# Two-layer state-space and stick-breaking attention forward pass over 512 tokens

A Trainium2 kernel in Tile, and a series of changes to it. Each change is traced through the code, then its result is given.

The kernel runs one forward pass for 512 tokens and 1024 features: a state-space block, a gated feed-forward stage, a stick-breaking attention block and a second feed-forward stage. Weights stream in the order of `PLAN` through the three-slot tags `raw`, `whi` and `wlo`; each is split into a rounded part and a remainder, and `product` sums three matmuls per weight tile into a PSUM bank. `manual_schedule` keeps the tensor engine in code order, so smaller work is placed among its products through `hooks`, with three `acc` and five `aux` banks. VectorE and ScalarE evacuate the banks into the 44 slots of tag `H` and into smaller tags, and a slot is released when all accesses to its tile are done. The decay values travel through the DRAM tile `rows`, which `load_rows` reads back broadcast over the partitions.

## The inputs

The reference program's inputs, by name, type and shape:

~~~text
x: float32 [1, 512, 1024]
p: float32 [2, 1, 512, 256]
attn_norm: float32 [2, 1024]
ffn_norm: float32 [2, 1024]
ple_norm: float32 [2, 1024]
ssm_in_proj: float32 [1, 1024, 5152]
ssm_conv_w: float32 [1, 4, 3072]
ssm_conv_b: float32 [1, 3072]
ssm_dt_bias: float32 [1, 32]
ssm_a_log: float32 [1, 32]
ssm_d: float32 [1, 32]
ssm_norm: float32 [1, 2048]
ssm_out_proj: float32 [1, 2048, 1024]
kv_norm: float32 [1024]
w_kv: float32 [1024, 2048]
w_q: float32 [1, 1024, 1024]
w_o: float32 [1, 1024, 1024]
ffn_up: float32 [2, 1024, 5632]
ffn_conv_w: float32 [2, 3, 5632]
ffn_conv_b: float32 [2, 5632]
ffn_down: float32 [2, 2816, 1024]
ple_gate: float32 [2, 1024, 1024]
ple_proj: float32 [2, 256, 1024]
final_norm: float32 [1024]
~~~

## The kernel

This version passes the check below.

~~~python
from contextlib import ExitStack, nullcontext
from functools import partial
import numpy as np
import concourse.bass as bass
import concourse.tile as tile
from concourse import mybir
from concourse._compat import with_exitstack
F32 = mybir.dt.float32
F32R = mybir.dt.float32r
AF = mybir.ActivationFunctionType
ALU = mybir.AluOpType
P = 128
T = 512
NCH = 4
KD = 8
NG = 4
NHEAD = 32
PRI = 60
MASKED = -(2.0 ** 100)
def _plan():
    def full(name, kt, ms):
        return [(name, k, m) for m in ms for k in range(kt)]
    o = full("in", 8, list(range(32, 40)) + [16, 17, 18, 19, 20])
    for q in range(11):
        o += full("in", 8, [q, 21 + q])
    o += full("in", 8, range(11, 16))
    o += [("out", k, m) for m in range(3) for k in range(8)]
    o += [("out", k, m) for m in range(3) for k in range(8, 12)] + full("out", 12, [3])
    o += [("out", k, m) for m in range(4) for k in range(12, 16)]
    o += full("out", 16, range(4, 8))
    for i in "01":
        o += full("up" + i, 8, [f for j in range(22) for f in (j, 22 + j)])
        o += full("dn" + i, 22, range(8))
        o += full("pp" + i, 2, range(8))
        o += full("pg" + i, 8, range(8))
        if i == "0":
            o += full("q", 8, [0]) + full("k", 8, [0]) + full("v", 8, [0])
            o += full("q", 8, [1])
            for p in range(8):
                if p < 7:
                    o += full("k", 8, [p + 1]) + full("v", 8, [p + 1])
                if p < 6:
                    o += full("q", 8, [p + 2])
            o += full("o", 6, range(3)) + [("o", 6, m) for m in range(3)] + full("o", 7, [3, 4, 5])
            o += [("o", 7, m) for m in range(6)] + full("o", 8, [6, 7])
    assert len(o) % 8 == 0
    return o
PLAN = _plan()
NUNIT = len(PLAN) // 8
PRM = {}
_o = 0
for _n, _w in (
    ("fn0", 8), ("pn0", 8), ("an1", 8), ("fn1", 8), ("pn1", 8), ("kvn", 8), ("fin", 8),
    ("scw", 96), ("scb", 24), ("fcw0", 132), ("fcb0", 44), ("fcw1", 132), ("fcb1", 44),
    ("snw", 16), ("dsk", 16), ("dtb", 32), ("alog", 32),
):
    PRM[_n] = (_o, _o + _w)
    _o += _w
NPRM = _o
class Weights:
    def __init__(self, nc, pool, src, ahead=2):
        self.nc, self.pool, self.src, self.ahead = nc, pool, src, ahead
        self.units, self.made, self.pos, self.gains = {}, 0, 0, {}
    def make(self, u, between=None):
        nc = self.nc
        raw = self.pool.tile([P, 8, P], F32, tag="raw", name="raw", bufs=3)
        cuts = 2 if u < 1 else 1
        parts = [slice(c * 8 // cuts, (c + 1) * 8 // cuts) for c in range(cuts)]
        for c, part in enumerate(parts):
            nc.sync.dma_start(
                out=raw[:, part].rearrange("p k m -> p (k m)"),
                in_=self.src[u][:, c * KD * P // cuts:(c + 1) * KD * P // cuts],
            )
            if between:
                between()
        name = PLAN[8 * u][0]
        if name in self.gains:
            nc.gpsimd.tensor_tensor(
                out=raw, in0=raw, in1=self.gains[name].unsqueeze(2).to_broadcast([P, 8, P]), op=ALU.mult
            )
        hi = self.pool.tile([P, 8, P], F32R, tag="whi", name="whi", bufs=3)
        lo = self.pool.tile([P, 8, P], F32R, tag="wlo", name="wlo", bufs=3)
        for c, part in enumerate(parts):
            e = nc.gpsimd if u == 0 and c else nc.vector
            nc.scalar.copy(out=hi[:, part], in_=raw[:, part])
            e.tensor_tensor(out=lo[:, part], in0=raw[:, part], in1=hi[:, part].bitcast(F32), op=ALU.subtract)
        self.units[u] = (hi, lo)
    def next(self, what):
        assert PLAN[self.pos] == what, (PLAN[self.pos], what)
        u, i = divmod(self.pos, 8)
        while self.made < min(NUNIT, u + 1 + self.ahead):
            self.make(self.made)
            self.made += 1
        self.pos += 1
        hi, lo = self.units[u]
        return hi[:, i], lo[:, i]
@with_exitstack
def tile_yoco(ctx: ExitStack, tc: tile.TileContext, xT, pT, prm, cst, csb, wdt, wts, out, dbg=None):
    nc = tc.nc
    V, G, A, PE = nc.vector, nc.gpsimd, nc.scalar, nc.tensor
    const = ctx.enter_context(tc.tile_pool(name="const", bufs=1))
    wp = ctx.enter_context(tc.tile_pool(name="wp", bufs=3))
    sb = ctx.enter_context(tc.tile_pool(name="sb", bufs=1))
    dram = ctx.enter_context(tc.tile_pool(name="dram", bufs=1, space=bass.MemoryType.DRAM))
    ps = ctx.enter_context(tc.tile_pool(name="ps", bufs=1, space=bass.MemoryType.PSUM))
    ctx.enter_context(tc.manual_schedule(engines={mybir.EngineType.PE}))
    def H(dt=F32, shape=(P, T), name="h"):
        return sb.tile(list(shape), dt, tag="H", name=name, bufs=44)
    def S(tag, bufs, dt=F32, name=None):
        return sb.tile([P, T], dt, tag=tag, name=name or tag, bufs=bufs)
    def acc_bank(name="acc"):
        return ps.tile([P, T], F32, tag="acc", name=name, bufs=3)
    def aux_bank(name="aux"):
        return ps.tile([P, T], F32, tag="aux", name=name, bufs=5)
    wg = const.tile([P, KD + KD * NHEAD], F32, name="wg")
    nc.sync.dma_start(out=wg, in_=wdt)
    ga, wd = wg[:, 0:KD], wg[:, KD:].rearrange("p (k m) -> p k m", k=KD)
    wdr = const.tile([P, KD, 2 * NHEAD], F32R, name="wdr")
    A.copy(out=wdr[:, :, 0:NHEAD], in_=wd)
    V.tensor_tensor(
        out=wdr[:, :, NHEAD:], in0=wd, in1=wdr[:, :, 0:NHEAD].bitcast(F32), op=ALU.subtract
    )
    xt, xl = [], iter(range(KD))
    def load_x():
        for _ in range(KD // 2):
            x_k = sb.tile([P, T], F32, tag="X", name="x_k", bufs=8)
            nc.sync.dma_start(out=x_k, in_=xT[:, next(xl)])
            xt.append(x_k)
    wt = Weights(nc, wp, wts)
    wt.make(0, load_x)
    wt.made = 1
    pm = const.tile([P, NPRM], F32, name="pm")
    ct = const.tile([P, 288], F32, name="ct")
    ident, tri, id2 = ct[:, 0:128], ct[:, 128:256], ct[:, 256:288]
    onesr = const.tile([P, P], F32R, name="onesr")
    ones = onesr.bitcast(F32)
    mhalf = const.tile([P, 4], F32, name="mhalf")
    G.memset(mhalf, -0.5)
    def par(n):
        return pm[:, PRM[n][0]:PRM[n][1]]
    hi_act = [None]
    def split(src, gain=None, hi_eng="a", lo_eng="v", hi=None, lo=None):
        hi = hi or H(F32R, name="hi")
        lo = lo or H(F32R, name="lo")
        if gain is None:
            (A.copy if hi_eng == "a" else V.tensor_copy)(out=hi, in_=src)
            (V if lo_eng == "v" else G).tensor_tensor(out=lo, in0=src, in1=hi.bitcast(F32), op=ALU.subtract)
        else:
            if hi_eng == "a":
                hi_act[0] = A.activation(out=hi, in_=src, func=AF.Identity, scale=gain)
            else:
                V.tensor_scalar(out=hi, in0=src, scalar1=gain, scalar2=None, op0=ALU.mult)
            V.scalar_tensor_tensor(
                out=lo, in0=src, scalar=gain, in1=hi.bitcast(F32), op0=ALU.mult, op1=ALU.subtract
            )
        return hi, lo
    def product(acc, name, m, ks, rhs, start=True, stop=True, hooks=None):
        ks = list(ks)
        for n, k in enumerate(ks):
            if hooks and n in hooks:
                hooks[n]()
            wh, wl = wt.next((name, k, m))
            xh, xl = rhs[k]
            PE.matmul(acc, lhsT=wl, rhs=xh, start=start and n == 0, stop=False)
            PE.matmul(acc, lhsT=wh, rhs=xl, start=False, stop=False)
            PE.matmul(acc, lhsT=wh, rhs=xh, start=False, stop=stop and n == len(ks) - 1)
    class Norm:
        def __init__(self, n, eps, kt, late=False):
            self.n, self.eps, self.kt, self.k, self.r = n, eps, kt, 0, None
            self.late, self.acc = late, S("acc_sq", 1)
        def add(self, src, cuts=1):
            last = self.k == self.kt - 1
            t = self.acc if self.k == 0 else S("sq", 2)
            for c in range(cuts):
                cs = slice(c * T // cuts, (c + 1) * T // cuts)
                A.activation(out=t[:, cs], in_=src[:, cs], func=AF.Square)
            self.sq = t
            if self.k and not (last and self.late):
                G.tensor_tensor(out=self.acc, in0=self.acc, in1=t, op=ALU.add)
            self.k += 1
        def sums(self):
            pt = aux_bank("nsum")
            for n, a in enumerate([self.acc, self.sq] if self.late else [self.acc]):
                for c in range(NCH):
                    PE.matmul(
                        pt[:, c:c + 1], lhsT=a[:, c * P:(c + 1) * P], rhs=ones[:, 0:1],
                        start=n == 0 and c == 0, stop=n == int(self.late) and c == NCH - 1, skip_group_check=True,
                    )
            with tc.high_priority(offset=100):
                self.scales(pt)
        def scales(self, pt):
            ms = const.tile([P, NCH], F32, tag="ms", name="ms", bufs=2)
            V.tensor_scalar(
                out=ms, in0=pt[:, 0:NCH], scalar1=1.0 / self.n, scalar2=self.eps, op0=ALU.mult, op1=ALU.add
            )
            G.tensor_tensor(out=ms, in0=ms, in1=mhalf, op=ALU.pow)
            cut = [slice(c * P, (c + 1) * P) for c in range(NCH)]
            if self.late:
                self.dg = [S("dg", 2)]
                for c, cs in enumerate(cut):
                    if c % 2:
                        A.activation(out=self.dg[0][:, cs], in_=ident, func=AF.Identity, scale=ms[:, c:c + 1])
                    else:
                        V.tensor_scalar(
                            out=self.dg[0][:, cs], in0=ident, scalar1=ms[:, c:c + 1], scalar2=None, op0=ALU.mult
                        )
                return
            hi, lo = self.dg = S("dg", 2, F32R), S("dg", 2, F32R)
            for c, cs in enumerate(cut):
                V.tensor_scalar(out=hi[:, cs], in0=ident, scalar1=ms[:, c:c + 1], scalar2=None, op0=ALU.mult)
                V.scalar_tensor_tensor(
                    out=lo[:, cs], in0=ident, scalar=ms[:, c:c + 1], in1=hi[:, cs].bitcast(F32),
                    op0=ALU.mult, op1=ALU.subtract,
                )
        def spread(self):
            self.pr = aux_bank("nspr")
            for n, a in enumerate(self.dg):
                PE.matmul(
                    self.pr, lhsT=ones if self.late else onesr, rhs=a, start=n == 0, stop=n == len(self.dg) - 1
                )
            self.r = S("r", 2)
            A.copy(out=self.r, in_=self.pr)
    def residual(k, acc, norm, gain):
        V.tensor_tensor(out=xt[k], in0=acc, in1=xt[k], op=ALU.add)
        r = split(xt[k], gain)
        norm.add(xt[k])
        return r
    LO = [slice(0, 64), slice(64, 128)]
    n0 = Norm(1024, 1e-6, KD)
    xg = []
    for k in range(KD):
        xg.append(split(xt[k], ga[:, k:k + 1], hi_eng="va"[k % 2]))
    last_hi = hi_act[0]
    dt_ps = aux_bank()
    b0 = acc_bank()
    for k in range(KD):
        for i in range(2):
            PE.matmul(
                dt_ps[0:64], lhsT=wdr[:, k], rhs=xg[k][i], start=k == 0 and i == 0, stop=k == KD - 1 and i == 1,
            )
        product(b0, "in", 32, [k], xg, start=k == 0, stop=k == KD - 1)
    for k in range(KD):
        with tc.issue_after(last_hi.ins) if k > 2 else nullcontext():
            n0.add(xt[k])
    nc.sync.dma_start(out=ct, in_=cst)
    nc.sync.dma_start(out=pm, in_=prm)
    V.tensor_scalar(out=onesr, in0=ident, scalar1=0.0, scalar2=1.0, op0=ALU.mult, op1=ALU.add)
    for a in (par("scw"), par("scb")):
        V.tensor_scalar(out=a, in0=a, scalar1=0.5, scalar2=None, op0=ALU.mult)
    for i in "01":
        cw = par("fcw" + i).rearrange("p (j two k) -> p j two k", two=2, k=3)[:, :, 0]
        cb = par("fcb" + i).rearrange("p (j two) -> p j two", two=2)[:, :, 0]
        V.tensor_scalar(out=cw, in0=cw, scalar1=0.5, scalar2=None, op0=ALU.mult)
        V.tensor_scalar(out=cb, in0=cb, scalar1=0.5, scalar2=None, op0=ALU.mult)
    def conv(acc, r, w, b, taps, f):
        t = S("t", 2)
        V.tensor_tensor(out=t, in0=acc, in1=r, op=ALU.mult)
        c = S("c", 3)
        A.activation(
            out=c, in_=t, func=AF.Identity, scale=w[:, f * taps + taps - 1:f * taps + taps], bias=b[:, f:f + 1]
        )
        for s in range(1, taps):
            i = f * taps + taps - 1 - s
            V.scalar_tensor_tensor(
                out=c[:, s:], in0=t[:, :T - s], scalar=w[:, i:i + 1], in1=c[:, s:], op0=ALU.mult, op1=ALU.add
            )
        return c
    def xbc_ps(f, hooks=None):
        acc = acc_bank()
        product(acc, "in", 16 + f, range(KD), xg, hooks=hooks)
        return acc
    def xbc(f, acc=None):
        acc = acc or xbc_ps(f)
        with tc.high_priority(offset=PRI):
            return silu_conv(f, acc)
    def silu_conv(f, acc):
        c = conv(acc, n0.r, par("scw"), par("scb"), 4, f)
        th = S("th", 1)
        A.activation(out=th, in_=c, func=AF.Tanh)
        o = H(name="xbc") if f < 16 else sb.tile([P, T], F32, tag="X", name="bc", bufs=8)
        V.scalar_tensor_tensor(out=o, in0=th, scalar=1.0, in1=c, op0=ALU.add, op1=ALU.mult)
        return o
    b1 = xbc_ps(17)
    b2 = xbc_ps(18, hooks={0: n0.sums, 6: n0.spread})
    dtr = S("e", 3, name="dtr")
    with tc.high_priority(offset=200):
        V.tensor_tensor(out=dtr[0:64], in0=dt_ps[0:64], in1=n0.r[0:64], op=ALU.mult)
    bT = [xbc(16, b0), xbc(17, b1), xbc(18, b2)]
    tok = H(shape=(P, 4, P), name="tok")
    dt, acs, dst, esum = (tok[:, i] for i in range(4))
    tmp = S("d", 6, name="tmp").rearrange("p (i m) -> p i m", m=P)
    xd, u, sx, q_ = (tmp[:, i] for i in range(4))
    tm2 = S("d", 6, name="tm2").rearrange("p (i m) -> p i m", m=P)
    s2, mx, ea, adt = (tm2[:, i] for i in range(4))
    def dt_part1():
        pt = aux_bank()
        for c in range(NCH):
            PE.matmul(
                pt[:, c * 32:(c + 1) * 32], lhsT=dtr[0:64, c * P:(c + 1) * P], rhs=id2[0:64], start=True, stop=True
            )
        with tc.high_priority(offset=400):
            dt_chain(pt)
    def dt_chain(pt):
        V.tensor_tensor(
            out=xd.rearrange("p (c h) -> p c h", c=NCH), in0=pt[:, 0:P].rearrange("p (c h) -> p c h", c=NCH),
            in1=par("dtb").unsqueeze(1).to_broadcast([P, NCH, NHEAD]), op=ALU.add,
        )
        V.tensor_scalar(out=mx, in0=xd, scalar1=0.0, scalar2=None, op0=ALU.max)
        V.scalar_tensor_tensor(out=u, in0=mx, scalar=-2.0, in1=xd, op0=ALU.mult, op1=ALU.add)
        A.activation(out=u, in_=u, func=AF.Exp)
        V.tensor_scalar(out=sx, in0=u, scalar1=2.0, scalar2=None, op0=ALU.add)
        V.reciprocal(out=sx, in_=sx)
        V.tensor_tensor(out=sx, in0=sx, in1=u, op=ALU.mult)
        V.tensor_tensor(out=s2, in0=sx, in1=sx, op=ALU.mult)
        V.tensor_scalar(out=q_, in0=s2, scalar1=1.0 / 15, scalar2=None, op0=ALU.mult)
        for k in (13, 11, 9, 7, 5, 3):
            V.scalar_tensor_tensor(out=q_, in0=q_, scalar=1.0 / k, in1=s2, op0=ALU.add, op1=ALU.mult)
        V.scalar_tensor_tensor(out=q_, in0=q_, scalar=1.0, in1=sx, op0=ALU.add, op1=ALU.mult)
        V.scalar_tensor_tensor(out=dt, in0=q_, scalar=2.0, in1=mx, op0=ALU.mult, op1=ALU.add)
        A.activation(out=ea[:, 0:NHEAD], in_=par("alog"), func=AF.Exp)
        V.scalar_tensor_tensor(
            out=adt.rearrange("p (c h) -> p c h", c=NCH), in0=dt.rearrange("p (c h) -> p c h", c=NCH), scalar=-1.0,
            in1=ea[:, 0:NHEAD].unsqueeze(1).to_broadcast([P, NCH, NHEAD]), op0=ALU.mult, op1=ALU.mult,
        )
    def dt_part2():
        pa = aux_bank()
        PE.matmul(pa[:, 0:P], lhsT=tri, rhs=adt, start=True, stop=True)
        PE.matmul(pa[:, P:2 * P], lhsT=ones, rhs=adt, start=True, stop=True)
        V.tensor_copy(out=acs, in_=pa[:, 0:P])
        V.tensor_tensor(out=dst, in0=pa[:, P:2 * P], in1=acs, op=ALU.subtract)
        A.activation(out=dst, in_=dst, func=AF.Exp)
        A.activation(out=esum, in_=pa[:, P:2 * P], func=AF.Exp)
    rows = dram.tile([NHEAD, T], F32, name="rows")
    def dt_part3():
        pr = aux_bank()
        for c in range(NCH):
            PE.transpose(out=pr[0:NHEAD, c * P:(c + 1) * P], in_=acs[:, c * 32:(c + 1) * 32], identity=ident)
        rs = S("t", 2, name="rs")
        V.tensor_copy(out=rs[0:NHEAD], in_=pr[0:NHEAD])
        nc.sync.dma_start(out=rows, in_=rs[0:NHEAD])
    bT.append(xbc(19, xbc_ps(19, hooks={3: dt_part1})))
    cT = [xbc(20), xbc(21), xbc(22, xbc_ps(22, hooks={6: dt_part2})), xbc(23)]
    def heads(a, g):
        return lambda c: a[:, c * 32 + g * 8:c * 32 + g * 8 + 8].unsqueeze(2).to_broadcast([P, 8, 64])
    def v8(a):
        return a.rearrange("p (h d) -> p h d", h=8)
    xs = {}
    GRP, ROWS, PAIR = {}, {}, {}
    def grp_a(g):
        pcb = aux_bank("pcb")
        for c in range(NCH):
            cs = slice(c * P, (c + 1) * P)
            PE.matmul(pcb[:, cs], lhsT=bT[g][:, cs], rhs=cT[g][:, cs], start=True, stop=True)
        cb = H(name="cb")
        V.tensor_tensor(
            out=cb.rearrange("p (c l) -> p c l", c=NCH), in0=pcb.rearrange("p (c l) -> p c l", c=NCH),
            in1=tri.unsqueeze(1).to_broadcast([P, NCH, P]), op=ALU.mult,
        )
        pb = aux_bank("pb")
        for c in range(NCH - 1):
            PE.transpose(out=pb[:, c * P:(c + 1) * P], in_=bT[g][:, c * P:(c + 1) * P], identity=ident)
        btok = H(name="btok")
        A.copy(out=btok[:, 0:3 * P], in_=pb[:, 0:3 * P])
        GRP[g] = dict(cb=cb, btok=btok, xr=[], xrd=[], prev=[None])
    def grp_x(g, c):
        px = aux_bank("px")
        for j in range(4):
            PE.transpose(out=px[:, j * P:(j + 1) * P], in_=xs[4 * g + j][:, c * P:(c + 1) * P], identity=ident)
        x_c = H(name="xr")
        with tc.high_priority(offset=150):
            V.tensor_tensor(out=v8(x_c), in0=v8(px), in1=heads(dt, g)(c), op=ALU.mult)
            GRP[g]["xr"].append(x_c)
            if c < NCH - 1:
                xd_c = H(name="xrd")
                G.tensor_tensor(out=v8(xd_c), in0=v8(x_c), in1=heads(dst, g)(c), op=ALU.mult)
                GRP[g]["xrd"].append(xd_c)
    def grp_s(g, c):
        G_ = GRP[g]
        pst = aux_bank("pst")
        PE.matmul(pst, lhsT=G_["btok"][:, c * P:(c + 1) * P], rhs=G_["xrd"][c], start=True, stop=True)
        st = H(name="st")
        if c == 0:
            A.copy(out=st, in_=pst)
        else:
            G.tensor_tensor(out=v8(st), in0=v8(G_["prev"][c]), in1=heads(esum, g)(c), op=ALU.mult)
            V.tensor_tensor(out=st, in0=pst, in1=st, op=ALU.add)
        G_["prev"].append(st)
    def load_rows(q):
        ROWS[q] = []
        for h in (2 * q, 2 * q + 1):
            d = S("d", 6)
            nc.sync.dma_start(out=d, in_=rows[h:h + 1].to_broadcast([P, T]))
            ROWS[q].append(d)
    def pair_a(q):
        g, j = divmod(q, 4)
        cb = GRP[g]["cb"]
        mts = []
        e = S("e", 3)
        for i in range(2):
            h = 2 * q + i
            d = ROWS[q][i]
            A.activation(out=e[LO[i], P:], in_=d[LO[i], P:], func=AF.Exp)
            for c in range(NCH):
                cs = slice(c * P, (c + 1) * P)
                A.activation(
                    out=d[:, cs], in_=d[:, cs], func=AF.Relu, scale=-1.0, bias=acs[:, c * 32 + h:c * 32 + h + 1]
                )
            A.activation(out=d, in_=d, func=AF.Exp, scale=-1.0)
            (G if i else V).tensor_tensor(out=d, in0=d, in1=cb, op=ALU.mult)
            mts.append(d)
        PAIR[q] = (mts, e)
    def pair_b(q, sz):
        g, j = divmod(q, 4)
        mts, e = PAIR.pop(q)
        xr, prev = GRP[g]["xr"], GRP[g]["prev"]
        py = aux_bank("py")
        for c in range(NCH):
            for i in range(2):
                PE.matmul(
                    py[i * 64:(i + 1) * 64, c * P:(c + 1) * P], lhsT=xr[c][:, (2 * j + i) * 64:(2 * j + i + 1) * 64],
                    rhs=mts[i][:, c * P:(c + 1) * P], start=True, stop=True,
                )
        po = aux_bank("po")
        for c in range(1, NCH):
            cs = slice(c * P, (c + 1) * P)
            PE.matmul(po[:, cs], lhsT=prev[c][:, j * P:(j + 1) * P], rhs=cT[g][:, cs], start=True, stop=True)
        V.tensor_tensor(out=e[:, P:], in0=po[:, P:], in1=e[:, P:], op=ALU.mult)
        y = H(name="y")
        V.scalar_tensor_tensor(
            out=y, in0=xs[q], scalar=par("dsk")[:, q:q + 1], in1=py, op0=ALU.mult, op1=ALU.add
        )
        G.tensor_tensor(out=y[:, P:], in0=y[:, P:], in1=e[:, P:], op=ALU.add)
        V.scalar_tensor_tensor(out=y, in0=sz, scalar=0.5, in1=y, op0=ALU.mult, op1=ALU.mult)
        return y
    def z_tile(q, hooks=None):
        acc = acc_bank()
        product(acc, "in", q, range(KD), xg, hooks=hooks)
        t = S("t", 2)
        V.tensor_tensor(out=t, in0=acc, in1=n0.r, op=ALU.mult)
        th = S("th", 1)
        A.activation(out=th, in_=t, func=AF.Tanh, scale=0.5)
        o = H(name="sz")
        V.scalar_tensor_tensor(out=o, in0=th, scalar=1.0, in1=t, op0=ALU.add, op1=ALU.mult)
        return o
    gn = [None] * 16
    gts, gnorm = {}, {}
    def grp_norm(g):
        for j in range(4):
            f = 4 * g + j
            V.scalar_tensor_tensor(
                out=gts[f], in0=gts[f], scalar=par("snw")[:, f:f + 1], in1=gnorm[g].r, op0=ALU.mult, op1=ALU.mult
            )
            if dbg:
                dbg("g", f, gts[f])
            gn[f] = split(gts[f], hi=S("ot", 8, F32R) if f < 8 else None)
    for j in range(4):
        xs[j] = xbc(j, xbc_ps(j, hooks={0: dt_part3}) if j == 0 else None)
        if j == 1:
            load_rows(0)
            load_rows(1)
        if j == 2:
            grp_a(0)
    xs[4] = xbc(4)
    pair_a(0)
    szs = {}
    accs = []
    nrm = Norm(1024, 1e-6, KD)
    for q in range(16):
        g, j = divmod(q, 4)
        if j == 0:
            gnorm[g] = Norm(512, 1e-5, 4)
        if 0 < q < 15:
            load_rows(q + 1)
        hk = {1: gnorm[g - 1].sums, 7: gnorm[g - 1].spread} if j == 1 and g else None
        if j == 0:
            hk = {n: partial(grp_x, g, c) for c, n in enumerate((3, 4, 5, 6) if g else (4, 5, 6, 7))}
        if q < 11:
            szs[q] = z_tile(q, hooks=hk)
        elif q < 13:
            szs[2 * q - 11] = z_tile(2 * q - 11, hooks=hk)
        elif q == 13:
            szs[15] = z_tile(15, hooks=hk)
        else:
            accs.append(acc_bank())
            product(accs[-1], "out", q - 13, range(8), gn, stop=False)
        if j == 1 and g:
            grp_norm(g - 1)
        if q < 15:
            pair_a(q + 1)
        if j == 1 and g < 3:
            grp_a(g + 1)
        hx = {n: partial(grp_s, g, c) for c, n in enumerate((1, 3, 5) if g else (3, 5, 7))} if j == 0 else None
        if q < 11:
            xs[q + 5] = xbc(q + 5, xbc_ps(q + 5, hooks=hx))
        elif q < 13:
            szs[2 * q - 10] = z_tile(2 * q - 10, hooks=hx)
        gts[q] = pair_b(q, szs.pop(q))
        gnorm[g].add(gts[q])
        if q == 13:
            accs.append(acc_bank())
            product(accs[-1], "out", 0, range(8), gn, stop=False)
    for k in range(KD):
        xt[k] = sb.tile([P, T], F32, tag="X", name="x_k", bufs=8)
        nc.sync.dma_start(out=xt[k], in_=xT[:, k])
    product(accs[0], "out", 0, range(8, 12), gn, start=False, stop=False)
    product(accs[1], "out", 1, range(8, 12), gn, start=False, stop=False)
    product(accs[2], "out", 2, range(8, 12), gn, start=False, stop=False, hooks={0: gnorm[3].sums})
    accs.append(aux_bank("acc3"))
    product(accs[3], "out", 3, range(12), gn, stop=False, hooks={2: gnorm[3].spread})
    grp_norm(3)
    xg = []
    def res_out(m, acc):
        xg.append(residual(m, acc, nrm, par("fn0")[:, m:m + 1]))
        if dbg:
            dbg("x1", m, xt[m])
    for m in range(4):
        product(accs[m], "out", m, range(12, 16), gn, start=False)
        res_out(m, accs[m])
    for m in range(4, KD):
        acc = acc_bank()
        product(acc, "out", m, range(16), gn)
        res_out(m, acc)
    def layer_tail(i, xg, nrm, nrm_next, next_split):
        h, cs, wait = [], [], []
        def glu(acc, f):
            cs.append(conv(acc, nrm.r, par(f"fcw{i}"), par(f"fcb{i}"), 3, f))
            if f % 2:
                c0, c1 = cs[-2:]
                th = S("th", 1)
                A.activation(out=th, in_=c0, func=AF.Tanh)
                V.scalar_tensor_tensor(out=th, in0=th, scalar=1.0, in1=c0, op0=ALU.add, op1=ALU.mult)
                hf = S("d", 6, name="hf")
                G.tensor_tensor(out=hf, in0=th, in1=c1, op=ALU.mult)
                h.append(split(hf))
        for f in range(44):
            acc = acc_bank()
            m = f // 2 + 22 * (f % 2)
            product(acc, f"up{i}", m, range(KD), xg, hooks={0: {7: nrm.sums}, 1: {6: nrm.spread}}.get(f))
            wait.append((acc, f))
            if f >= 1:
                for a_ in wait:
                    glu(*a_)
                wait = []
        nrm = Norm(1024, 1e-6, KD)
        pk = []
        for k in range(2):
            p_k = S("e", 3, name="p_k") if k else S("t", 2, name="p_k")
            nc.sync.dma_start(out=p_k, in_=pT[i][:, k])
            hi, lo = S("d", 6, F32R, name="ph"), S("d", 6, F32R, name="pl")
            A.copy(out=hi, in_=p_k)
            V.tensor_tensor(out=lo, in0=p_k, in1=hi.bitcast(F32), op=ALU.subtract)
            pk.append((hi, lo))
        xg = []
        for m in range(KD):
            acc = acc_bank()
            product(acc, f"dn{i}", m, range(22), h)
            xg.append(residual(m, acc, nrm, par(f"pn{i}")[:, m:m + 1]))
            if dbg:
                dbg(f"xf{i}", m, xt[m])
        pp = []
        for m in range(KD):
            acc = acc_bank()
            product(acc, f"pp{i}", m, range(2), pk)
            pp_m = H(name="pp")
            A.copy(out=pp_m, in_=acc)
            pp.append(pp_m)
        nrm.sums()
        res = []
        for m in range(KD):
            acc = acc_bank()
            product(acc, f"pg{i}", m, range(KD), xg, hooks={6: nrm.spread} if m == 0 else None)
            t = S("t", 2)
            cuts = 1 if next_split or m < KD - 1 else 2
            for c in range(cuts):
                cs = slice(c * T // cuts, (c + 1) * T // cuts)
                V.tensor_tensor(out=t[:, cs], in0=acc[:, cs], in1=nrm.r[:, cs], op=ALU.mult)
                A.activation(out=t[:, cs], in_=t[:, cs], func=AF.Tanh, scale=0.5)
            for c in range(cuts):
                cs = slice(c * T // cuts, (c + 1) * T // cuts)
                V.scalar_tensor_tensor(
                    out=t[:, cs], in0=t[:, cs], scalar=1.0, in1=pp[m][:, cs], op0=ALU.add, op1=ALU.mult
                )
                V.scalar_tensor_tensor(
                    out=xt[m][:, cs], in0=t[:, cs], scalar=0.5, in1=xt[m][:, cs], op0=ALU.mult, op1=ALU.add
                )
            if next_split:
                res.append(split(xt[m]))
            nrm_next.add(xt[m], cuts)
            if not next_split:
                res.append(H(name="xo"))
                A.activation(out=res[m], in_=xt[m], func=AF.Identity, scale=par("fin")[:, m:m + 1])
            if dbg:
                dbg(f"xp{i}", m, xt[m])
        return res
    n_kv = Norm(1024, 1e-6, KD)
    wt.gains = {"q": par("an1"), "k": par("kvn"), "v": par("kvn")}
    xg = layer_tail(0, xg, nrm, n_kv, True)
    cbt = S("d", 6, name="cbt")
    nc.sync.dma_start(out=cbt, in_=csb)
    cr = H(F32R, name="cr")
    A.copy(out=cr, in_=cbt)
    ntri, nones, mask = cr[:, 0:128], cr[:, 128:256], cr[:, 256:512]
    identr = const.tile([P, P], F32R, name="identr")
    A.copy(out=identr, in_=ident)
    qs, ks, vs = {}, {}, {}
    def proj(name, m, hooks=None):
        acc = acc_bank()
        product(acc, name, m, range(KD), xg, hooks=hooks)
        return acc
    def q_split(p, acc):
        t = S("t", 2)
        V.scalar_tensor_tensor(out=t, in0=acc, scalar=0.125, in1=n_kv.r, op0=ALU.mult, op1=ALU.mult)
        qs[p] = []
        for i in range(2):
            me, ot = LO[i], LO[1 - i]
            qh, ql = H(F32R, name="qh"), H(F32R, name="ql")
            V.tensor_copy(out=qh[me], in_=t[me])
            V.tensor_copy(out=qh[ot], in_=t[me])
            V.tensor_tensor(out=ql[me], in0=t[me], in1=qh[me].bitcast(F32), op=ALU.subtract)
            V.tensor_copy(out=ql[ot], in_=ql[me].bitcast(F32))
            qs[p].append((qh, ql))
    def k_split(p, acc):
        t = S("t", 2)
        V.tensor_tensor(out=t, in0=acc, in1=n_kv.r, op=ALU.mult)
        ks[p] = []
        for i in range(2):
            me, ot = LO[i], LO[1 - i]
            kk = H(F32R, name="kk")
            V.tensor_copy(out=kk[me], in_=t[me])
            V.tensor_tensor(out=kk[ot], in0=t[me], in1=kk[me].bitcast(F32), op=ALU.subtract)
            ks[p].append(kk)
    def v_evac(p, acc):
        t = S("t", 2, name="v")
        V.tensor_tensor(out=t, in0=acc, in1=n_kv.r, op=ALU.mult)
        vs[p] = t
    def v_split(p):
        t = vs[p]
        pv = acc_bank("pv")
        for c in range(NCH):
            PE.transpose(out=pv[:, c * P:(c + 1) * P], in_=t[:, c * P:(c + 1) * P], identity=ident)
        pv4 = pv.rearrange("p (c i d) -> p c i d", c=NCH, i=2)
        vs[p] = []
        for i in range(2):
            vv = H(F32R, shape=(P, NCH, 2, 64), name="vv")
            A.copy(out=vv[:, :, 0], in_=pv4[:, :, i])
            V.tensor_tensor(out=vv[:, :, 1], in0=pv4[:, :, i], in1=vv[:, :, 0].bitcast(F32), op=ALU.subtract)
            vs[p].append(vv)
    PARTS = [[(0, 2, 0), (1, 2, 256)], [(0, 3, 0), (0, 1, 128)], [(1, 3, 0), (1, 1, 128)], [(0, 0, 0)], [(1, 0, 0)]]
    def scores(p, parts):
        z = aux_bank("z")
        for n, (i, b, c0) in enumerate(parts):
            w = T - b * P
            for m in range(2):
                PE.matmul(
                    z[:, c0:c0 + w], lhsT=ks[p][i][:, b * P:(b + 1) * P], rhs=qs[p][i][m][:, b * P:],
                    start=n == 0 and m == 0, stop=False, skip_group_check=True,
                )
        cols = [c0 for _, _, c0 in parts]
        if len(cols) == 1:
            PE.matmul(z[:, 0:P], lhsT=identr, rhs=mask[:, 0:P], start=False, stop=True, skip_group_check=True)
        else:
            zz = z.rearrange("p (a b) -> p a b", b=cols[1])[:, 0:2, 0:P]
            PE.matmul(
                zz, lhsT=identr, rhs=mask.rearrange("p (a b) -> p a b", b=P),
                start=False, stop=True, skip_group_check=True,
            )
        return z
    def att_a(p):
        zs, es, sp = [], [], []
        for n, parts in enumerate(PARTS):
            z = scores(p, parts)
            e = S("d", 6, name="e") if n < 3 else S("c", 3, name="e")
            A.activation(out=e, in_=z, func=AF.Abs)
            last = A.activation(out=e, in_=e, func=AF.Exp, scale=-1.0)
            zs.append(z)
            es.append(e)
        with tc.issue_after(last.ins):
            for z, e in zip(zs, es):
                ln = A.activation(out=e, in_=e, func=AF.Ln, bias=1.0)
        for z, e in zip(zs, es):
            V.scalar_tensor_tensor(out=e, in0=z, scalar=0.0, in1=e, op0=ALU.max, op1=ALU.add)
            hi, lo = H(F32R, name="sh"), H(F32R, name="sl")
            V.tensor_copy(out=hi, in_=e)
            G.tensor_tensor(out=lo, in0=e, in1=hi.bitcast(F32), op=ALU.subtract)
            sp.append((hi, lo))
        return zs, sp, ln
    def att_b(p, zs, sp, ln):
        s2, sa, sc = sp[0], sp[1], sp[2]
        more = {
            1: [(384, 512, sa, 0), (256, 512, s2, 0)],
            0: [(128, 256, sa, 0), (384, 512, sc, 0)],
            2: [(384, 512, sc, 0), (256, 512, s2, 256)],
            3: [(128, 512, sa, 128), (256, 512, s2, 0), (384, 512, sa, 0)],
            4: [(128, 512, sc, 128), (256, 512, s2, 256), (384, 512, sc, 0)],
        }
        ws = {}
        for n in (1, 0, 2, 3, 4):
            z = zs[n]
            mm = [(z, ntri, s_) for s_ in sp[n]]
            for c0, c1, t_, f0 in more[n]:
                mm += [(z[:, c0:c1], nones, s_[:, f0:f0 + c1 - c0]) for s_ in t_]
            for k, (o_, l_, r_) in enumerate(mm):
                PE.matmul(o_, lhsT=l_, rhs=r_, start=False, stop=k == len(mm) - 1, skip_group_check=True)
            w = S("c", 3, name="w")
            with tc.issue_after(ln.ins):
                A.activation(out=w, in_=z, func=AF.Exp)
            hi, lo = H(F32R, name="wh"), H(F32R, name="wl")
            V.tensor_copy(out=hi, in_=w)
            (V if n > 2 else G).tensor_tensor(out=lo, in0=w, in1=hi.bitcast(F32), op=ALU.subtract)
            ws[n] = (hi, lo)
        return ws
    o_t = []
    def att_c(p, ws, bank=acc_bank):
        ot = S("e", 3)
        for i in range(2):
            po = bank("pav")
            mm = []
            for b, t_, f0 in ((0, ws[3 + i], 0), (1, ws[1 + i], 128), (2, ws[0], i * 256), (3, ws[1 + i], 0)):
                mm += [(po[:, b * P:], vs[p][i][:, b], s_[:, f0:f0 + T - b * P]) for s_ in t_]
            for n, (o_, l_, r_) in enumerate(mm):
                PE.matmul(
                    o_, lhsT=l_.rearrange("p a d -> p (a d)"), rhs=r_, start=n == 0, stop=n == len(mm) - 1,
                )
            tp = S("th", 1, name="tp")
            with tc.high_priority(offset=300):
                A.copy(out=tp[0:64], in_=po[64:128])
                V.tensor_tensor(out=ot[LO[i]], in0=po[0:64], in1=tp[0:64], op=ALU.add)
        if dbg:
            dbg("o", p, ot)
        o_t.append(split(ot, hi_eng="v", lo_eng="g" if p < 7 else "v", lo=S("ot", 8, F32R)))
    qa = proj("q", 0)
    ka = proj("k", 0, hooks={2: n_kv.sums})
    va = proj("v", 0, hooks={1: n_kv.spread})
    q_split(0, qa)
    k_split(0, ka)
    v_evac(0, va)
    qa = proj("q", 1)
    v_split(0)
    q_split(1, qa)
    ws = None
    for p in range(8):
        zz = att_a(p)
        if p:
            att_c(p - 1, ws)
        if p < 7:
            kp = proj("k", p + 1)
            with tc.high_priority(offset=200):
                k_split(p + 1, kp)
            vp = proj("v", p + 1)
            with tc.high_priority(offset=200):
                v_evac(p + 1, vp)
        if p == 7:
            for m in (1, 2):
                accs.append(acc_bank())
                product(accs[m], "o", m, range(6), o_t, stop=False)
        ws = att_b(p, *zz)
        if p < 7:
            v_split(p + 1)
        if p < 6:
            q_split(p + 2, proj("q", p + 2))
        if p == 6:
            accs = [acc_bank()]
            product(accs[0], "o", 0, range(6), o_t, stop=False)
    for m in range(3):
        product(accs[m], "o", m, [6], o_t, start=False, stop=False)
    for m in (3, 4):
        accs.append(aux_bank("acc_o"))
        product(accs[m], "o", m, range(7), o_t, stop=False)
    att_c(7, ws, aux_bank)
    accs.append(aux_bank("acc_o"))
    product(accs[5], "o", 5, range(7), o_t, stop=False)
    nrm = Norm(1024, 1e-6, KD)
    xg = []
    for m in range(KD):
        if m < 6:
            acc = accs[m]
            product(acc, "o", m, [7], o_t, start=False)
        else:
            acc = acc_bank()
            product(acc, "o", m, range(KD), o_t)
        xg.append(residual(m, acc, nrm, par("fn1")[:, m:m + 1]))
        if dbg:
            dbg("x4", m, xt[m])
    n_f = Norm(1024, 1e-6, KD, late=True)
    xo = layer_tail(1, xg, nrm, n_f, False)
    n_f.sums()
    n_f.spread()
    for k in range(KD):
        g = k in (1, 4, 6)
        (G if g else V).tensor_tensor(out=xo[k], in0=xo[k], in1=n_f.r if g else n_f.pr, op=ALU.mult)
        nc.sync.dma_start(out=out[:, k], in_=xo[k])
def _feat(v):
    return np.ascontiguousarray(v.reshape(-1, P, *v.shape[1:]).swapaxes(0, 1)).reshape(P, -1)
def _layout(i):
    a = {k: np.asarray(v) for k, v in i.items()}
    d = {}
    d["xT"] = np.ascontiguousarray(a["x"][0].T.reshape(KD, P, T).transpose(1, 0, 2))
    d["pT"] = np.ascontiguousarray(a["p"][:, 0].transpose(0, 2, 1).reshape(2, 2, P, T).transpose(0, 2, 1, 3))
    up_order = [o for j in range(22) for o in (j, 22 + j)]
    cols = []
    for l in range(2):
        cols += [_feat(a["attn_norm"][l])] if l else []
        cols += [_feat(a["ffn_norm"][l]), _feat(a["ple_norm"][l])]
    cols += [_feat(a["kv_norm"]), _feat(a["final_norm"])]
    cols += [_feat(a["ssm_conv_w"][0].T), _feat(a["ssm_conv_b"][0])]
    for l in range(2):
        cw = a["ffn_conv_w"][l].T.reshape(44, P, 3)[up_order].reshape(-1, 3)
        cb = a["ffn_conv_b"][l].reshape(44, P)[up_order].reshape(-1)
        cols += [_feat(cw), _feat(cb)]
    cols += [_feat(a["ssm_norm"][0]), _feat(np.repeat(a["ssm_d"][0], 64))]
    cols += [np.broadcast_to(a["ssm_dt_bias"][0], (P, 32)), np.broadcast_to(a["ssm_a_log"][0], (P, 32))]
    d["prm"] = np.ascontiguousarray(np.concatenate(cols, axis=1))
    r = np.arange(P)
    ident = np.eye(P, dtype=np.float32)
    tri = (r[:, None] <= r[None, :]).astype(np.float32)
    id2 = ((r[:, None] % 32 == np.arange(32)[None, :]) & (r[:, None] < 64)).astype(np.float32)
    d["cst"] = np.concatenate([ident, tri, id2], axis=1)
    ntri = -(r[:, None] >= r[None, :]).astype(np.float32)
    mask = np.where(r[:, None] >= r[None, :], np.float32(MASKED), np.float32(0.0)).astype(np.float32)
    d["csb"] = np.concatenate([ntri, -np.ones((P, P), np.float32), mask, mask], axis=1)
    w = a["ssm_in_proj"][0]
    d["wdt"] = np.concatenate([_feat(a["attn_norm"][0]), _feat(w[:, 5120:])], axis=1)
    mats = {
        "in": w[:, :5120],
        "out": a["ssm_out_proj"][0], "q": a["w_q"][0], "k": a["w_kv"][:, :1024], "v": a["w_kv"][:, 1024:],
        "o": a["w_o"][0],
    }
    for l in range(2):
        mats[f"up{l}"], mats[f"dn{l}"] = a["ffn_up"][l], a["ffn_down"][l]
        mats[f"pg{l}"], mats[f"pp{l}"] = a["ple_gate"][l], a["ple_proj"][l]
    wts = np.empty((NUNIT, P, 8, P), np.float32)
    for n, (name, k, m) in enumerate(PLAN):
        wts[n // 8, :, n % 8] = mats[name][k * P:(k + 1) * P, m * P:(m + 1) * P]
    d["wts"] = wts.reshape(NUNIT, P, 8 * P)
    return d
_ORDER = ["xT", "pT", "prm", "cst", "csb", "wdt", "wts"]
def kernel(**inputs):
    import concourse.bacc as _bacc
    import concourse.tile as _tile
    from concourse.bass_utils import run_bass_kernel_spmd as _run
    lay = _layout(inputs)
    nc = _bacc.Bacc("TRN2", target_bir_lowering=False, num_devices=1)
    arrays, args = {}, []
    for name in _ORDER:
        arrays[f"in_{name}"] = lay[name]
        args.append(nc.dram_tensor(f"in_{name}", lay[name].shape, F32, kind="ExternalInput").ap())
    args.append(nc.dram_tensor("out_0", (P, KD, T), F32, kind="ExternalOutput").ap())
    with _tile.TileContext(nc) as tc:
        tile_yoco(tc, *args)
    r = _run(nc, [arrays], core_ids=[0])
    got = np.asarray(r.results[0]["out_0"])
    return np.ascontiguousarray(got.transpose(2, 1, 0).reshape(1, T, KD * P))
~~~

## The check

Each version is built for the chip and then run in the instruction-level simulator with its race detector on. The run must end, and the outputs must be finite and agree with the reference within bounds. A version can fail by a data race (a PSUM bank conflict among them), a semaphore race, a deadlock, NaN or inf, wrong values, a read of memory that it has not written, or a refusal by the build. The simulator fills memory that was never written with NaN and refuses most reads of bytes that still belong to an earlier tile. Tile gives a tile its slot at its first write; tiles of one tag take their slots in the order in which the code first writes them, while other ready work may be reordered; a deadlock over slots is found when the kernel is built.

## Change 1, to the kernel above

~~~diff
--- before.py
+++ after.py
@@ -477,7 +477,7 @@
         if q < 11:
             szs[q] = z_tile(q, hooks=hk)
         elif q < 13:
-            szs[2 * q - 11] = z_tile(2 * q - 11, hooks=hk)
+            szs[2 * q - 11] = z_tile(2 * q - 11)
         elif q == 13:
             szs[15] = z_tile(15, hooks=hk)
         else:
@@ -485,11 +485,20 @@
             product(accs[-1], "out", q - 13, range(8), gn, stop=False)
         if j == 1 and g:
             grp_norm(g - 1)
+        if j == 0 and g:
+            grp_s(g, 0)
         if q < 15:
             pair_a(q + 1)
+        if j == 0:
+            if g:
+                grp_s(g, 1)
         if j == 1 and g < 3:
             grp_a(g + 1)
-        hx = {n: partial(grp_s, g, c) for c, n in enumerate((1, 3, 5) if g else (3, 5, 7))} if j == 0 else None
+        hx = {3: partial(grp_s, g, 2)} if j == 0 else None
+        if q == 0:
+            hx = {n: partial(grp_s, 0, c) for c, n in enumerate((3, 5, 7))}
+        if j == 3 and g < 3:
+            hx = {n: partial(grp_x, g + 1, c) for c, n in enumerate((3, 5, 6, 7))}
         if q < 11:
             xs[q + 5] = xbc(q + 5, xbc_ps(q + 5, hooks=hx))
         elif q < 13:
~~~

For groups after the first, the change moves `grp_s` for chunks 0 and 1 out of the hooks to either side of `pair_a`, and adds next-group `grp_x` hooks at `j == 3`. Two things are to be checked: whether the 44 slots of tag `H` suffice for every `xr` and `xrd` tile the `grp_x` calls write, and whether `grp_s` and `pair_b` index the right chunk's tile in `xr` and `xrd`.

At `q == 3` the new hooks start from 35 `H` tiles; seven `grp_x` tiles, `xs[8]` and `y` make 44. At `q == 7` they start from 39, and the sixth waits for `pair_b(7)`'s matmuls to release seven tiles. At `q == 11` they start from 43: 16 `xg`, `tok`, five `xs`, `cb`, `btok`, four `xr`, three `st`, eight `lo`, three `y`, one `sz`. The first `xr` takes slot 44. Three waiting `px` plus `py` and `po` of `pair_b(11)` need exactly five aux banks, and those matmuls release seven tiles. Six more tiles and `sz` refill 44. `z_tile(2 * q - 11)` has no hooks, so the tensor engine reaches `grp_s(3, 0)`, whose matmul frees an `xrd` for `y`. At the end of `q == 12` the count is 44 again, and `y` of `pair_b(12)` waits for the matmuls of `z_tile(15)`, the last readers of `xg`. The slots suffice.

At `q` 4 and 8, `hk` repeats `grp_x`, so `xr` lists eight tiles and `xrd` six. Appends follow chunk order, so `xr[c]` and `xrd[c]` name chunk `c` of the first batch. The second batch has no reader outside its own call. All three `grp_s` calls precede the group's first `pair_b`.

Verdict: it passes the check.

Result: the version passed the check.

## Change 2, on top of change 1

~~~diff
--- before.py
+++ after.py
@@ -81,7 +81,7 @@
         hi = self.pool.tile([P, 8, P], F32R, tag="whi", name="whi", bufs=3)
         lo = self.pool.tile([P, 8, P], F32R, tag="wlo", name="wlo", bufs=3)
         for c, part in enumerate(parts):
-            e = nc.gpsimd if u == 0 and c else nc.vector
+            e = nc.gpsimd if name == "in" and (u == 0 and c or 2 < u and (u < 16 or u % 2)) else nc.vector
             nc.scalar.copy(out=hi[:, part], in_=raw[:, part])
             e.tensor_tensor(out=lo[:, part], in0=raw[:, part], in1=hi[:, part].bitcast(F32), op=ALU.subtract)
         self.units[u] = (hi, lo)
@@ -339,7 +339,7 @@
         V.tensor_copy(out=rs[0:NHEAD], in_=pr[0:NHEAD])
         nc.sync.dma_start(out=rows, in_=rs[0:NHEAD])
     bT.append(xbc(19, xbc_ps(19, hooks={3: dt_part1})))
-    cT = [xbc(20), xbc(21), xbc(22, xbc_ps(22, hooks={6: dt_part2})), xbc(23)]
+    cT = [xbc(20), xbc(21), xbc(22, xbc_ps(22, hooks={6: dt_part2})), xbc(23, xbc_ps(23, hooks={4: dt_part3}))]
     def heads(a, g):
         return lambda c: a[:, c * 32 + g * 8:c * 32 + g * 8 + 8].unsqueeze(2).to_broadcast([P, 8, 64])
     def v8(a):
@@ -471,9 +471,9 @@
             gnorm[g] = Norm(512, 1e-5, 4)
         if 0 < q < 15:
             load_rows(q + 1)
-        hk = {1: gnorm[g - 1].sums, 7: gnorm[g - 1].spread} if j == 1 and g else None
-        if j == 0:
-            hk = {n: partial(grp_x, g, c) for c, n in enumerate((3, 4, 5, 6) if g else (4, 5, 6, 7))}
+        hk = {7: gnorm[g - 1].spread} if j == 1 and g else None
+        if q == 0:
+            hk = {n: partial(grp_x, 0, c) for c, n in enumerate((4, 5, 6, 7))}
         if q < 11:
             szs[q] = z_tile(q, hooks=hk)
         elif q < 13:
@@ -503,6 +503,8 @@
             xs[q + 5] = xbc(q + 5, xbc_ps(q + 5, hooks=hx))
         elif q < 13:
             szs[2 * q - 10] = z_tile(2 * q - 10, hooks=hx)
+        if j == 0 and g:
+            gnorm[g - 1].sums()
         gts[q] = pair_b(q, szs.pop(q))
         gnorm[g].add(gts[q])
         if q == 13:
~~~

The change sends many "in" `lo` subtractions to GpSimd, adds a `dt_part3` hook on tile 23, keeps `grp_x` hooks in `hk` only at `q == 0`, and calls `gnorm[g - 1].sums` before `pair_b`. Two things are to be checked: whether `sums` reads `acc_sq` after all four adds of its group, and whether every `load_rows` reads `rows` as written from finished `acs`.

`Norm.add` writes `self.acc` with a Square on its first call and adds into it on GpSimd on the next three, because `late` is false. The fourth call for group g - 1 ends iteration 4g - 1. `gnorm[g - 1].sums()` stands in iteration 4g, so its matmuls read the tile after all four adds. `acc_sq` has one slot, and group g's first Square is traced after those matmuls. `spread`, hook 7 of iteration 4g + 1, follows `scales`. Group 3 keeps its `sums` hook in the "out" products.

`dt_part2`, hook 6 of tile 22, copies `acs` out of `pa`. `dt_part3` runs twice, at hook 4 of tile 23 and at hook 0 of `xs[0]`; both calls transpose that finished `acs` and store all 32 rows. `load_rows(0)` first stands at `j == 1`, behind both stores, which carry equal values, and the tracked accesses of `rows` order every load after them.

Groups 1 to 3 take their four `grp_x` calls from `hx` at `j == 3`. The GpSimd subtractions touch only SBUF tiles.

Verdict: it passes the check.

Result: the version passed the check.

## Change 3, to the kernel above

~~~diff
--- before.py
+++ after.py
@@ -454,7 +454,7 @@
                 dbg("g", f, gts[f])
             gn[f] = split(gts[f], hi=S("ot", 8, F32R) if f < 8 else None)
     for j in range(4):
-        xs[j] = xbc(j, xbc_ps(j, hooks={0: dt_part3}) if j == 0 else None)
+        xs[j] = xbc(j)
         if j == 1:
             load_rows(0)
             load_rows(1)
~~~

The change builds `xs[0]` with a plain `xbc(j)`, as for the other three tiles, dropping the hook argument that named `dt_part3`. Two things are to be checked: whether the "in" products still ask for weights in the order of `PLAN`, and whether `rows` holds the transposed `acs` before `load_rows` reads it.

`xbc(j)` leaves `acc` at `None`, so `acc = acc or xbc_ps(f)` calls `product(acc, "in", 16 + f, range(KD), xg, hooks=hooks)` with no hooks. For `f` equal to 0 it asks for ("in", 0, 16) to ("in", 7, 16), which `PLAN` lists directly after blocks 32 to 39. `dt_part3` consists of four transposes, one copy and one DMA, and takes nothing from `wt`. The weight order therefore holds.

`nc.sync.dma_start(out=rows, in_=rs[0:NHEAD])` inside `dt_part3` is the only line that writes `rows`. Defining the function executes nothing. The remaining `dt_part` hooks name `dt_part1` on tile 19 and `dt_part2` on tile 22, and `dt_part2` ends with `acs`, `dst` and `esum` in SBUF. No store into the DRAM tile is left.

At `j == 1`, `load_rows(0)` reads `rows[h:h + 1].to_broadcast([P, T])`. No earlier write exists to wait for, so the DMA starts on memory that was never written, and all 128 × 512 elements it reads are the simulator's NaN fill. `pair_a` would use those values as decays.

Verdict: it produces NaN or inf.

Result: the version produced NaN or inf.

~~~text
NonfiniteError: rows_347 has 65536 nan elements, 100%
~~~

## Change 4, to the kernel above

~~~diff
--- before.py
+++ after.py
@@ -58,7 +58,8 @@
     _o += _w
 NPRM = _o
 class Weights:
-    def __init__(self, nc, pool, src, ahead=2):
+    def __init__(self, tc, pool, src, ahead=2):
+        self.tc, nc = tc, tc.nc
         self.nc, self.pool, self.src, self.ahead = nc, pool, src, ahead
         self.units, self.made, self.pos, self.gains = {}, 0, 0, {}
     def make(self, u, between=None):
@@ -82,8 +83,9 @@
         lo = self.pool.tile([P, 8, P], F32R, tag="wlo", name="wlo", bufs=3)
         for c, part in enumerate(parts):
             e = nc.gpsimd if u == 0 and c else nc.vector
-            nc.scalar.copy(out=hi[:, part], in_=raw[:, part])
-            e.tensor_tensor(out=lo[:, part], in0=raw[:, part], in1=hi[:, part].bitcast(F32), op=ALU.subtract)
+            with self.tc.high_priority(offset=120) if name == "in" and u > 2 else nullcontext():
+                nc.scalar.copy(out=hi[:, part], in_=raw[:, part])
+                e.tensor_tensor(out=lo[:, part], in0=raw[:, part], in1=hi[:, part].bitcast(F32), op=ALU.subtract)
         self.units[u] = (hi, lo)
     def next(self, what):
         assert PLAN[self.pos] == what, (PLAN[self.pos], what)
@@ -126,7 +128,7 @@
             x_k = sb.tile([P, T], F32, tag="X", name="x_k", bufs=8)
             nc.sync.dma_start(out=x_k, in_=xT[:, next(xl)])
             xt.append(x_k)
-    wt = Weights(nc, wp, wts)
+    wt = Weights(tc, wp, wts)
     wt.make(0, load_x)
     wt.made = 1
     pm = const.tile([P, NPRM], F32, name="pm")
@@ -273,12 +275,13 @@
         acc = acc or xbc_ps(f)
         with tc.high_priority(offset=PRI):
             return silu_conv(f, acc)
+    conv_end = []
     def silu_conv(f, acc):
         c = conv(acc, n0.r, par("scw"), par("scb"), 4, f)
         th = S("th", 1)
-        A.activation(out=th, in_=c, func=AF.Tanh)
+        at = A.activation(out=th, in_=c, func=AF.Tanh)
         o = H(name="xbc") if f < 16 else sb.tile([P, T], F32, tag="X", name="bc", bufs=8)
-        V.scalar_tensor_tensor(out=o, in0=th, scalar=1.0, in1=c, op0=ALU.add, op1=ALU.mult)
+        conv_end[:] = [at, V.scalar_tensor_tensor(out=o, in0=th, scalar=1.0, in1=c, op0=ALU.add, op1=ALU.mult)]
         return o
     b1 = xbc_ps(17)
     b2 = xbc_ps(18, hooks={0: n0.sums, 6: n0.spread})
@@ -460,10 +463,14 @@
             load_rows(1)
         if j == 2:
             grp_a(0)
+    with tc.issue_after(conv_end[0].ins), tc.issue_after(conv_end[1].ins):
+        pair_a(0)
     xs[4] = xbc(4)
-    pair_a(0)
     szs = {}
     accs = []
+    def do_pair(q):
+        gts[q] = pair_b(q, szs.pop(q))
+        gnorm[q // 4].add(gts[q])
     nrm = Norm(1024, 1e-6, KD)
     for q in range(16):
         g, j = divmod(q, 4)
@@ -483,6 +490,8 @@
         else:
             accs.append(acc_bank())
             product(accs[-1], "out", q - 13, range(8), gn, stop=False)
+        if j == 1:
+            do_pair(q - 1)
         if j == 1 and g:
             grp_norm(g - 1)
         if q < 15:
@@ -494,11 +503,11 @@
             xs[q + 5] = xbc(q + 5, xbc_ps(q + 5, hooks=hx))
         elif q < 13:
             szs[2 * q - 10] = z_tile(2 * q - 10, hooks=hx)
-        gts[q] = pair_b(q, szs.pop(q))
-        gnorm[g].add(gts[q])
         if q == 13:
             accs.append(acc_bank())
             product(accs[-1], "out", 0, range(8), gn, stop=False)
+        if j:
+            do_pair(q)
     for k in range(KD):
         xt[k] = sb.tile([P, T], F32, tag="X", name="x_k", bufs=8)
         nc.sync.dma_start(out=xt[k], in_=xT[:, k])
~~~

The change raises the priority of later "in" weight splits, traces `pair_a(0)` before `xs[4]` behind `conv_end`, and runs each group's first `pair_b` one iteration later. Two things are to be checked: whether the slots of tags `d`, `e` and `H` suffice while that `pair_b` is pending, and whether the `issue_after` edges form no cycle with the data and slot dependencies of `pair_a(0)`.

Each `load_rows` writes two of the six `d` slots. At `q == 5`, `load_rows(6)` joins the live pairs 4 and 5: six tiles, and `do_pair(4)` frees two before the next load; iterations 1, 9 and 13 count alike. `do_pair(q - 1)` precedes `pair_a(q + 1)`, so at most two `e` tiles live in three slots. At `q == 9`, `H` holds 16 `xg`, `tok`, six `xs`, two `cb`, `btok`, four `xr`, three `st`, eight `lo`, one `y` and one `sz`: 43, and the new `y` makes 44. At `q == 11` two `sz` reach 44, and `y` follows matmuls that release `xr` and `st`. At the end of `q == 12` it is 44 again, and the next `sz` follows `z_tile(15)`'s matmuls, the last readers of `xg`.

`conv_end` holds the Tanh and the final VectorE product of `xs[3]`. Both depend on `xbc_ps(3)` and on tags `t`, `c`, `th` and `H`, none of which `pair_a(0)` writes. Its inputs `d`, `cb` and `acs` come from earlier code too. Every edge points forward, so no cycle exists.

Verdict: it passes the check.

Result: the version passed the check.

## Change 5, on top of change 4

~~~diff
--- before.py
+++ after.py
@@ -490,7 +490,7 @@
         else:
             accs.append(acc_bank())
             product(accs[-1], "out", q - 13, range(8), gn, stop=False)
-        if j == 1:
+        if 0 < q < 14:
             do_pair(q - 1)
         if j == 1 and g:
             grp_norm(g - 1)
@@ -498,7 +498,7 @@
             pair_a(q + 1)
         if j == 1 and g < 3:
             grp_a(g + 1)
-        hx = {n: partial(grp_s, g, c) for c, n in enumerate((1, 3, 5) if g else (3, 5, 7))} if j == 0 else None
+        hx = {n: partial(grp_s, g, c) for c, n in enumerate((3, 5, 7))} if j == 0 else None
         if q < 11:
             xs[q + 5] = xbc(q + 5, xbc_ps(q + 5, hooks=hx))
         elif q < 13:
@@ -506,7 +506,7 @@
         if q == 13:
             accs.append(acc_bank())
             product(accs[-1], "out", 0, range(8), gn, stop=False)
-        if j:
+        if q > 12:
             do_pair(q)
     for k in range(KD):
         xt[k] = sb.tile([P, T], F32, tag="X", name="x_k", bufs=8)
~~~

The change runs `do_pair(q - 1)` after the z tile for every `q` from 1 to 13, and puts all `grp_s` hooks at 3, 5 and 7. Two things are to be checked: whether each `gnorm[g]` receives its four adds before `sums` reads them, and whether `H` slots and aux banks can be freed for `grp_x` when the previous group's last `pair_b` follows it on the tensor engine.

For groups 0 to 2, pairs 4g to 4g + 3 reach `gnorm[g]` in iterations 4g + 1 to 4g + 4, and its `sums` is hook 1 of iteration 4g + 5. Group 3 is added in iterations 13 to 15, before its `sums` after the loop. Every `sums` reads four adds.

At `q == 11`, after `z_tile(11)`, `H` holds 16 `xg`, `tok`, `xs[10]` to `xs[15]`, `cb` and `btok` of group 3, four `xr` and three `st` of group 2, eight `lo`, two `y` and two `sz`: 44. `do_pair(10)` needs a slot for `y`, so its `py` bank stays occupied. The first release on the tensor engine's path is `pair_b(11)`, the last reader of group 2's seven tiles.

It stands in iteration 12 behind `z_tile(2 * q - 11, hooks=hk)`, whose hooks take four aux banks for `px`. Their `xr` tiles come after `y` in tag `H`, so no `px` is evacuated. Four `px` and one `py` hold all five banks, pair 11's `py` gets none, the in-order tensor engine stops, and `y` waits for ever.

Verdict: it deadlocks.

Result: the version deadlocked.

~~~text
DeadlockException: Deadlock detected!
Tile x_k_2976 (needed by I-2977, InstDMACopy from kernel.py::513) is waiting for a slot of tag 'X' of pool 'sb' (bufs=8); all of that tag's slots are held by bc_545, bc_587, x_k_2964, x_k_2966, x_k_2968, x_k_2970, x_k_2972, x_k_2974.
Tile d_2671 (needed by I-2672, InstDMACopy from kernel.py::395) is waiting for a slot of tag 'd' (without tag= or offset=, a tile's tag is its name) of pool 'sb' (bufs=6); all of that tag's slots are held by d_2275, d_2277, d_2394, d_2396, d_2509, d_2511.
Tile e_2605 (needed by I-2606, InstActivation from kernel.py::405) is waiting for a slot of tag 'e' (without tag= or offset=, a tile's tag is its name) of pool 'sb' (bufs=3); all of that tag's slots are held by e_2205, e_2337, e_2456.
[cut]
~~~

## Change 6, on top of change 4

~~~diff
--- before.py
+++ after.py
@@ -83,9 +83,8 @@
         lo = self.pool.tile([P, 8, P], F32R, tag="wlo", name="wlo", bufs=3)
         for c, part in enumerate(parts):
             e = nc.gpsimd if u == 0 and c else nc.vector
-            with self.tc.high_priority(offset=120) if name == "in" and u > 2 else nullcontext():
-                nc.scalar.copy(out=hi[:, part], in_=raw[:, part])
-                e.tensor_tensor(out=lo[:, part], in0=raw[:, part], in1=hi[:, part].bitcast(F32), op=ALU.subtract)
+            nc.scalar.copy(out=hi[:, part], in_=raw[:, part])
+            e.tensor_tensor(out=lo[:, part], in0=raw[:, part], in1=hi[:, part].bitcast(F32), op=ALU.subtract)
         self.units[u] = (hi, lo)
     def next(self, what):
         assert PLAN[self.pos] == what, (PLAN[self.pos], what)
@@ -498,7 +497,7 @@
             pair_a(q + 1)
         if j == 1 and g < 3:
             grp_a(g + 1)
-        hx = {n: partial(grp_s, g, c) for c, n in enumerate((1, 3, 5) if g else (3, 5, 7))} if j == 0 else None
+        hx = {n: partial(grp_s, g, c) for c, n in enumerate((3, 5, 7))} if j == 0 else None
         if q < 11:
             xs[q + 5] = xbc(q + 5, xbc_ps(q + 5, hooks=hx))
         elif q < 13:
~~~

The change removes the raised priority from the weight splits and places the `grp_s` hooks of every group at 3, 5 and 7. Two things are to be checked: whether `prev` holds all the states that the group's first `pair_b` reads, and whether `raw`, `whi` and `wlo` slots can always be freed for the next unit with the splits at ordinary priority.

`product` over `range(KD)` counts `n` from 0 to 7, so hooks 3, 5 and 7 all fire. In iteration 4g the z tile's hooks call `grp_x` for all four chunks first, which fills `xrd[0]` to `xrd[2]`. Then `xbc_ps(q + 5, hooks=hx)`, or `z_tile(14)` at `q == 12`, calls `grp_s` for chunks 0, 1 and 2. `prev` starts as `[None]` and each call appends one `st`, so indices 1 to 3 exist. `do_pair(q - 1)` traces the group's first `pair_b` in iteration 4g + 1, and its `po` matmuls wait for those three writes.

`next` makes units until `made` reaches `u + 1 + ahead`, so units u, u + 1 and u + 2 share three slots per tag. Unit u + 2 is made at the first weight of unit u, when all matmuls of unit u - 1 stand earlier in the tensor engine's code order. Their completion frees `whi` and `wlo`; the copy and subtraction free `raw`. Each wait points to earlier code. Priority only orders ready work and adds no dependency, so the slots are always freed.

Verdict: it passes the check.

Result: the version passed the check.
